# A change to a kernel

A Trainium2 kernel in raw Bass. Each change is traced through the code before it is run; then its result is given, and at the end why.

## The inputs

From the reference program:

~~~python
D_MODEL = 1024
BATCH = 1
SEQ = 256
DEPTH = 1
GRID_W = 64
CTX_LEN = 256
HEAD_DIM = 64
A_HEADS = 4
R_HEADS = 4
R_DK = 64
R_DV = 128
A_QK = A_HEADS * 2 * HEAD_DIM
A_V = A_HEADS * 2 * HEAD_DIM
R_QK = R_HEADS * R_DK
R_V = R_HEADS * R_DV
D_IN = 2 * A_QK + A_V + 2 * R_QK + 2 * R_V
D_MIX = A_V + R_V
Q_BLOCK = 128
RET_CHUNK = 128
ROPE_BASE = 10000.0
N_EXPERTS = 64
N_GROUPS = 8
TOPK_GROUPS = 4
TOP_K = 8
D_EXPERT = D_MODEL // 4
D_SHARED = D_MODEL // 4
ROUTED_SCALE = 2.5
MOE_BLOCK = 128
NORM_EPS = 1e-6
DEPTH_2 = 2
CHUNK = 64
N_EVEN = (DEPTH_2 + 1) // 2
N_ODD = DEPTH_2 // 2
DEEPNORM_ALPHA = (2.0 * DEPTH_2) ** 0.25
DEEPNORM_BETA = (8.0 * DEPTH_2) ** -0.25
D_FF = 2816
N_SUB = 3
LN_EPS = 1e-5
RMS_EPS = 1e-6
NEG_INF = -1e30
A_HEADS_2 = 8
A_HEAD_DIM = 64
A_WIDTH = A_HEADS_2 * A_HEAD_DIM
IDX_HEADS = 8
IDX_DIM = 64
TOPK_MAX = 256
SPARSE_Q_BLOCK = 32
B_HEADS = 4
B_HEAD_DIM = 128
B_WIDTH = B_HEADS * B_HEAD_DIM
CONV_K = 4
EVEN_IN = sum(EVEN_SIZES)
C_HEADS = 16
def setup_inputs(seed=0):
    out = dict(first_inputs(seed))
    for name, value in second_inputs(seed + 1).items():
        if name != "x":
            out[name + "_2"] = value
    return out
def setup_inputs(seed=0):
    import zlib
    import numpy as np
    out = dict(_drawn_inputs(seed))
    spreads = {}
    factors = {'lambda_k1': 8.0,
     'lambda_q2': 8.0,
     'mod_b_2': 3.779,
     'gdn_a_log_2': 8.0,
     'gdn_dt_bias_2': 2.959,
     'gdn_norm_g_2': 8.0,
     'mla_q_norm_g_2': 8.0,
     'mla_kv_norm_g_2': 8.0}
    for name, (base, spread) in spreads.items():
        noise = np.random.default_rng([zlib.crc32(name.encode()), seed]).standard_normal(out[name].shape)
        drawn = base * np.exp(spread * noise) if base else spread * noise
        out[name] = __import__('jax').numpy.asarray(drawn.astype(out[name].dtype))
    for name, factor in factors.items():
        out[name] = (out[name] * factor).astype(out[name].dtype)
    return out
~~~

## The kernel

This version passes the check below. Parts that the changes do not touch are left out, as marked.

~~~python
import math
from contextlib import ExitStack
import numpy as np
import concourse.bass as bass
from concourse import mybir
P = 128
D = 1024
KT = D // P
T = 256
TT = T // P
HALF = 256
N_EXP = 64
# ... lines 13 to 15 left out
SLOT = KT * HALF
# ... lines 17 to 30 left out
FFN_UNITS = D_FF // HALF
# ... lines 32 to 68 left out
def shape_constants():
# ... lines 70 to 88 left out
    for kt in range(2):
# ... lines 90 to 92 left out
    for kt in range(2):
# ... lines 94 to 117 left out
    before = np.concatenate([(kt * P + p)[:, None] < tok[None, :] for kt in range(2)], axis=1).astype(np.float32)
# ... lines 119 to 124 left out
    return {"k_before": before, "k_moe": moe, "k_heads": heads, "k_always": always, "k_dist": dist, "k_dirs": dirs, "k_chunk": chunk, "k_rot": rot}
def build(nc, A, out, h2_rows, moe_rows):
# ... lines 127 to 132 left out
    with ctx:
        sems = {}
        def S(name):
            if name not in sems:
                sems[name] = ctx.enter_context(nc.semaphore(name))
            return sems[name]
        def sb(name, shape, dt=F32):
            return ctx.enter_context(nc.sbuf_tensor(name, shape, dt))
        BIG = sb("ring", [P, 17, SLOT])
# ... lines 142 to 144 left out
        XS = sb("x_streams", [P, 2, KT, T])
        H = sb("h", [P, 2, KT, T])
        SQ = sb("squares", [P, KT, T])
        HID = sb("hidden", [P, 2, 2, T])
        SIL = sb("silu_gate", [P, 2, 2, T])
        GW = sb("expert_weight", [P, 2, T])
# ... lines 151 to 157 left out
        CS = sb("silu_c", [P, 3, KT])
        RW = sb("router_w", [P, KT, N_EXP])
        BC = sb("broadcast_params", [P, 512])
        SM = sb("small", [P, 256])
        AACC = sb("ada_acc", [P, 4, HALF])
        MC = sb("moe_const", [P, 260])
# ... lines 164 to 166 left out
        PS = ctx.enter_context(nc.psum_tensor("ps", [P, 8, 512], F32))
        IDN, ONES = K0[:, 0:128], K0[:, 128:256]
        COS, SIN, SWP = K0[:, 256:512], K0[:, 512:768], K0[:, 768:896]
        AXS = XS[:, 0]
        X = XS[:, 1]
# ... lines 172 to 184 left out
        def small(at, n=1):
# ... lines 186 to 190 left out
        def take(name, bank, full=None, free=None):
# ... lines 192 to 209 left out
        def plan(name, bank, full=None, free=None):
            return settle(take(name, bank, full, free))
        loads = []
        released = []
        def load(view, width, rel):
# ... lines 215 to 223 stand in the diff
            plan(f"pj{j}", j % 3, free=("raw_ready", j + 1))
            plan(f"sw{j}", 3 + j % 2)
        for n in range(2):
# ... lines 227 to 229 left out
        for n in range(12):
# ... lines 231 to 236 left out
            load(A["w_in"][n], SLOT, rel)
        L_ADA, L_PROJ = 0, 8
# ... lines 239 to 255 left out
        def plan_out(tag, w):
            out_loads[tag] = len(loads)
            for n in range(4):
                last_free = {"wout": ("x_ready", 1), "hout": ("residual", 2), "mout": ("residual", 5)}[tag]
                u = plan(f"{tag}{n}", 4 + n, free=last_free if n == 3 else None)
                load(w[n], SLOT, u.full)
        plan_out("wout", A["w_out"])
        plan("ms_second", 0)
        plan("router", 1, free=("router_sigmoid", 1))
# ... lines 265 to 292 left out
        CELL = {part: n for n, part in enumerate(NEED)}
# ... lines 294 to 306 left out
        def plan_units(tag, n, gate, up, down):
# ... lines 308 to 323 left out
            for kind, e in order:
                if kind == "g":
                    load(gate[e], SLOT, uses[f"{tag}_gate{e}"].full)
                elif kind == "u":
                    load(up[e], SLOT, uses[f"{tag}_up{e}"].full)
                else:
                    load(down[e], SLOT, ("units_down", unit0 + e + 1))
            unit0 += n
            ph[tag] = q
        plan("ms_third", 1)
        def plan_ffn(tag, l, s):
            plan_units(tag, FFN_UNITS, A["ffn_gate"][2 * l + s], A["ffn_up"][2 * l + s], A["ffn_down"][2 * l + s])
# ... lines 336 to 354 left out
        hyb_turn = [hyb_slots[:n].count(kind) + 1 for n, kind in enumerate(hyb_slots)]
        L_HYB = len(loads)
        for n, kind in enumerate(hyb_slots):
            turn = hyb_turn[n]
            u = plan(f"hy{n}", n % 4, free=("cin_ready", turn) if kind == "bq" else ("bz_silu", turn) if kind == "bz"
                     else ("hy_copied", 6 + turn if kind == "av" else n + 1))
            load(A["hyb_in"][n], SLOT, u.full)
# ... lines 362 to 404 left out
        plan_out("hout", A["hyb_w_out"])
# ... lines 406 to 411 left out
        for n, w in enumerate([256, 256, 160]):
            u = plan(f"ml{n}", n, free=("latent_copied", n + 1))
            load(A[f"mla_in{n}"], KT * w, u.full)
# ... lines 415 to 421 left out
        for n in range(4):
            load(A["mla_q_up"][n], 3 * 384, uses[f"mq{2 * n + 1}"].full)
# ... lines 424 to 429 left out
        for n in range(2):
            load(A["mla_kv_up"][n], 2 * 1024, uses[f"mv{2 * n + 1}"].full)
        plan_attn("mla", 16)
        plan_out("mout", A["mla_w_out"])
# ... lines 434 to 438 left out
        def slot_view(L, width, kt=KT):
            return WR[:, L % SLOTS, 0:kt * width].rearrange("p (k n) -> p k n", k=kt)
        SQ1 = ar(4096, KT, 512)
# ... lines 442 to 455 left out
        SD = AXS.rearrange("p (s k) t -> p s k t", s=2)
        ATTM = HID[:, :, :, :].rearrange("p a b t -> p (a b) t")
        RETM = U_IN[:, 4:8, :]
# ... lines 459 to 465 stand in the diff
        XG = halves(AXS) + halves(U_IN)
        XGT = [MIX[:, 4 * b:4 * b + 4, :].rearrange("p a (c n) -> p a c n", c=2) for b in range(2)]
        YB = [MR[:, 0, 0:D], MR[:, 0, D:2 * D]] + halves(SQ)
# ... lines 469 to 473 left out
        C2_EARLY = SIL[:, :, :, :].rearrange("p a b t -> p (a b t)")
# ... lines 475 to 478 left out
        BEFORE = GW
        C_SLOT, C_ROW0, C_TOK, C_J64, C_J = MC[:, 0:64], MC[:, 64:66], MC[:, 66:68], MC[:, 68:100], MC[:, 100:132]
        C_EROW = MC[0:N_EXP, 132:260]
# ... lines 482 to 510 left out
        RS_, VN, ST = SQ[:, 0:2, :].rearrange("p a t -> p (a t)"), SQ[:, 2:4, :].rearrange("p a t -> p (a t)"), SQ[:, 4:6, :].rearrange("p a t -> p (a t)")
        OT = ar(17136, 4, T)
        OSQ = ar(7680, 4, T)
        L2SQ = SQ[:, :, :]
# ... lines 515 to 568 left out
        ROOT = {n: k + 1 for k, n in enumerate(["first", "heads_a", "heads_r", "second", "third", "l2", "delta", "latent"])}
        block = ctx.enter_context(nc.Block())
        @block.sync
        def _(sp):
            for s in range(2):
                sp.dma_start(XS[:, s].rearrange("p k t -> p (k t)"), A["streams"][s]).then_inc(S("streams_in"), 16)
            sp.dma_start(K0[:, :], A["k_always"][:, :]).then_inc(S("always_in"), 16)
# ... lines 576 to 583 left out
            fetch_all(L_ADA, 20)
            fetch_all(out_loads["wout"], 4)
            def shared(name, dst, slots):
                for slot in slots:
                    wait(sp, released[18 + slot])
                sp.dma_start(dst, A[name]).then_inc(S(f"{name}_in"), 16)
            def base(q, part, *free):
# ... lines 591 to 597 left out
                if part == "down":
                    src = A["exp_down"][2 * q * P:(2 * q + 2) * P, :].rearrange("(e p) n -> p e n", e=2)
                else:
                    expert = 2 * q + (part == "up_b")
                    src = A["exp_up"][expert * P:(expert + 1) * P, :].rearrange("p (a n) -> p a n", a=2)
# ... lines 603 to 644 left out
        def _(pe):
            mm = nc.tensor.matmul
            def weights(L):
                pe.wait_ge(S(f"weights_in{L % SLOTS}"), 16 * (L // SLOTS + 1))
            def open_bank(name):
                u = uses[name]
                if u.prev is not None:
                    wait(pe, u.prev.free)
                return PS[:, u.bank]
# ... lines 654 to 681 stand in the diff
                b = open_bank(f"sw{j}")
                pe.wait_ge(S("raw_ready"), j + 1)
# ... lines 684 to 689 stand in the diff
                wide = not (j < 4 or j in (8, 9))
                b = open_bank(f"pj{j}")
                for kt in range(KT):
# ... lines 693 to 698 left out
            for n in range(2):
                L = L_PROJ + 6 + n
                weights(L)
                w = slot_view(L, HALF)
# ... lines 703 to 708 left out
            def token_values(n):
                L = L_PROJ + 8 + n // 2
                weights(L)
                w = slot_view(L, HALF)
                b = open_bank(f"vt{n}")
                for m in range(2):
                    tt = 2 * (n % 2) + m
                    for kt in range(KT):
                        last = mm(b[:, m * HALF:(m + 1) * HALF], H[:, tt // 2, kt, (tt % 2) * P:(tt % 2 + 1) * P], w[:, kt, :],
# ... lines 718 to 734 left out
            def diff_turn(u):
                pe.wait_ge(S("diff_weights"), u + 1)
                b = open_bank(f"dt{u}")
                for kb in range(4):
                    last = nc.tensor.transpose(b[:, kb * P:(kb + 1) * P], PR[:, u % 2, 0, kb * P:(kb + 1) * P], IDN)
# ... lines 740 to 764 left out
            def head_spread(names, sel, row, ready):
                wait(pe, ready)
                for n, name in enumerate(names):
# ... lines 768 to 799 left out
            def project_out(tag, k, norm=None, halves=((0, KT),), between=None, first=None):
                for a, z in halves:
                    wait(pe, ("mix_ready", k) if z == KT else first)
                    for n in range(4):
                        L = out_loads[tag] + n
                        if a == 0:
                            weights(L)
                            open_bank(f"{tag}{n}")
                        w = slot_view(L, HALF)
# ... lines 809 to 825 left out
            def feature_sum(name, src, ready, k):
                pe.wait_ge(S(ready), k)
                b = open_bank(name)
# ... lines 829 to 836 stand in the diff
                for kt in range(KT):
                    last = mm(b[:, tt * N_EXP:(tt + 1) * N_EXP], U_IN[:, kt, tt * P:(tt + 1) * P], RW[:, kt, :],
                              start=kt == 0, stop=kt == KT - 1)
            full(last, "router")
            for n in range(4):
                b = open_bank(f"h2t{n}")
                tt, half = n // 2, n % 2
                for q in range(4):
                    last = nc.tensor.transpose(b[:, q * P:(q + 1) * P], U_IN[:, 4 * half + q, tt * P:(tt + 1) * P], IDN)
                full(last, f"h2t{n}")
            pe.wait_ge(S("shared_up_in"), 16)
            for g, name in enumerate(("sh_gate", "sh_up")):
# ... lines 849 to 856 left out
            mm(b[:, 0:64], BEFORE[:, 0, 0:P], ROUTE_X[:, 0, :], start=True, stop=True)
            mm(b[:, 64:128], BEFORE[:, 0, P:2 * P], ROUTE_X[:, 0, :], start=True, stop=False)
            mm(b[:, 64:128], BEFORE[:, 1, P:2 * P], ROUTE_X[:, 1, :], start=False, stop=True)
# ... lines 860 to 864 left out
            for kt in range(KT):
                b = open_bank(f"sh_y{kt // 2}") if kt % 2 == 0 else b
                for m in range(2):
                    last = mm(b[:, (kt % 2) * T:(kt % 2 + 1) * T], SH_DOWN[:, m, kt * P:(kt + 1) * P], HID[:, 0, m, :],
# ... lines 869 to 883 left out
            for q, src in enumerate((ROUTE_G, ROUTE_D)):
                for tt in range(TT):
                    last = nc.tensor.transpose(b[0:N_EXP, q * T + tt * P:q * T + (tt + 1) * P], src[:, tt, :], IDN)
            full(last, "ov_a")
            b = open_bank("ov_b")
            for tt in range(TT):
                nc.tensor.transpose(b[0:N_EXP, tt * P:(tt + 1) * P], ROUTE_W[:, tt, :], IDN)
            for q, src in enumerate((OV_BEG, OV_END)):
                last = nc.tensor.transpose(b[0:N_EXP, T + q * P:T + (q + 1) * P], src, IDN)
# ... lines 893 to 898 left out
            def gather_in(i):
                bs = [open_bank(f"mx{i}{x}") for x in "ab"]
                pe.wait_ge(S(f"rows_in{i % LOOKAHEAD}"), 16 * (i // LOOKAHEAD + 1))
                for k in range(KT):
                    last = nc.tensor.transpose(bs[k // 4][:, (k % 4) * P:(k % 4 + 1) * P], XG[i % LOOKAHEAD][:, k * P:(k + 1) * P], IDN)
# ... lines 904 to 924 left out
            def hidden_turn(i):
                b = open_bank(f"mh{i}")
                wait(pe, uses[f"mg{i}"].free)
                h = HID[:, i % 2, 0, :].rearrange("p (n m) -> p m n", m=2)
                for m in range(2):
                    last = nc.tensor.transpose(b[:, m * P:(m + 1) * P], h[:, m, :], IDN)
                full(last, f"mh{i}")
            def down(i):
# ... lines 933 to 942 left out
                ht = HID[:, i % 2, 1, :].rearrange("p (m n) -> p m n", m=2)
# ... lines 944 to 967 left out
            for k in range(0, 8, 2):
                wait(pe, back_in(1, k))
                for k in (k, k + 1):
                    for kt in range(KT):
                        mm(y_of(kt)[:, P:2 * P], ROWS[:, 1, k, kt * P:(kt + 1) * P], IDN,
                           start=k == 0 and kt % 2 == 0, stop=k == 7 and kt % 2 == 1)
            pe.wait_ge(S("routed"), ADDED)
            for kt in range(KT):
# ... lines 976 to 982 stand in the diff
                d_at = lambda e: q.L0 + (3 * e + 4 if e < q.n - 1 else 3 * q.n - 1)
                def open_up(e):
# ... lines 985 to 989 left out
                def first_up():
                    parts = open_up(0)
                    for L, u in parts:
                        weights(L)
                    for kt in range(KT):
                        u_ready(phase, kt)
                        for L, u in parts:
                            w = slot_view(L, HALF)
# ... lines 998 to 1002 left out
                def up(e):
                    for L, u in open_up(e):
                        weights(L)
                        w = slot_view(L, HALF)
# ... lines 1007 to 1011 left out
                def down(e, banks, first=False, last_unit=False):
                    w = slot_view(d_at(e), D, 2)
                    for kt in range(2 * banks[0], 2 * banks[-1] + 2):
                        for m in range(2):
                            ins = mm(y_of(kt), w[:, m, kt * P:(kt + 1) * P], HID[:, e % 2, m, :],
                                     start=first and m == 0 and kt % 2 == 0, stop=last_unit and m == 1 and kt % 2 == 1)
                    return ins
                def hidden(e):
                    pe.wait_ge(S("hidden_ready"), q.unit0 + e + 1)
                    weights(d_at(e))
# ... lines 1022 to 1040 left out
            def layer_norm(tag, k, ytag):
                b = open_bank(f"{tag}_sum")
                c = open_bank(f"{tag}_sq")
                for n, bank in enumerate((b, c)):
# ... lines 1045 to 1051 left out
                for kt in (6, 7):
                    pe.wait_ge(S("squared_part"), 4 * k + kt - 7)
                    last = mm(c[:, 0:T], ONES, SQ[:, kt, :], start=False, stop=kt == 7)
                full(last, f"{tag}_sq")
            def u_ready(phase, kt):
                for n, (a, _) in enumerate(GROUPS):
# ... lines 1058 to 1082 left out
            def pair_up(names, L0, phase):
                banks = [open_bank(x) for x in names]
                ws = []
                for n in range(2):
                    weights(L0 + n)
                    ws.append(slot_view(L0 + n, HALF))
                for kt in range(KT):
                    u_ready(phase, kt)
                    for n, b in enumerate(banks):
# ... lines 1092 to 1097 left out
            for n, kind in enumerate(hyb_slots):
# ... lines 1099 to 1102 left out
                L = L_HYB + n
                weights(L)
                w = slot_view(L, HALF)
# ... lines 1106 to 1122 left out
            for tt in range(TT):
                last = nc.tensor.transpose(b[0:4, T + tt * P:T + (tt + 1) * P], s_beta[:, 4 * tt:4 * tt + 4], IDN)
            full(last, "gd_rows")
            for n, name in enumerate(("l2_q", "l2_k")):
# ... lines 1127 to 1129 left out
            for tt in range(TT):
                last = nc.tensor.transpose(b[:, 4 * tt:4 * tt + 4], GRW[:, tt * P:(tt + 1) * P], IDN[0:4, 0:4])
            full(last, "gd_cols")
            pe.wait_ge(S("hy_copied"), 8)
            def attention(tag, heads, score, value, probs, att, beside=None):
# ... lines 1135 to 1155 left out
                for h in range(heads):
                    pe.wait_ge(S("att_weights"), k0 + h + 1)
                    b = open_bank(f"{tag}_t{h}")
                    for kb in range(TT):
                        for qt in range(TT):
                            last = nc.tensor.transpose(b[:, kb * T + qt * P:kb * T + (qt + 1) * P],
                                                       probs[:, h % 2, qt, kb * P:(kb + 1) * P], IDN)
# ... lines 1163 to 1195 left out
            for n in range(2):
                b = open_bank(f"gd_v{n}")
                for m in range(4):
                    h, tt = 2 * n + m // 2, m % 2
                    last = nc.tensor.transpose(b[:, m * P:(m + 1) * P], QKV[:, 8 + h, tt * P:(tt + 1) * P], IDN)
                full(last, f"gd_v{n}")
            b = open_bank("gd_k0")
            for h in range(4):
                last = nc.tensor.transpose(b[:, h * P:(h + 1) * P], QKV[:, 4 + h, 0:P], IDN)
# ... lines 1205 to 1273 left out
            L = L_MLA + 2
            weights(L)
            w = slot_view(L, 160)
# ... lines 1277 to 1299 left out
            for n in range(8):
                L = L_QUP + n // 2
                weights(L)
                w = slot_view(L, 384, 3)
# ... lines 1304 to 1313 left out
            for n in range(2):
                L = L_KVUP + n
                weights(L)
                w = slot_view(L, 1024, 2)
# ... lines 1318 to 1345 left out
        def _(act):
# ... lines 1347 to 1349 left out
            def full(name):
                wait(act, uses[name].full)
                return PS[:, uses[name].bank]
# ... lines 1353 to 1375 stand in the diff
            go(s_tmp[:, 8:16], s_tmp[:, 0:8], ACT.Exp, scale=-1.0).then_inc(S("softplus_exp"), 1)
            act.wait_ge(S("lam_sums"), 1)
            go(s_e, s_e, ACT.Exp).then_inc(S("lam_exp"), 1)
            ctx_copies = 0
            for j in range(12):
                b = full(f"pj{j}")
                wide = not (j < 4 or j in (8, 9))
                if wide:
                    dst = DK[:, j - 4, 0:T] if j < 8 else RK[:, j - 10, 0:T]
                    go(dst, b[:, 0:T], ACT.Copy)
# ... lines 1386 to 1388 left out
                freed(go(RAW[:, j % 2], src, ACT.Copy), f"pj{j}")
# ... lines 1390 to 1394 left out
            def value_copy(n):
                b = full(f"vt{n}")
                dst = (DV if n < 4 else RV)[:, 2 * (n % 2):2 * (n % 2) + 2, ((n // 2) % 2) * HALF:((n // 2) % 2 + 1) * HALF]
                freed(go(dst, b.rearrange("p (a n) -> p a n", a=2), ACT.Copy), f"vt{n}")
# ... lines 1399 to 1408 left out
            def diff_copy(u):
# ... lines 1410 to 1413 left out
                freed(go(AT[:, h % 2, :, qt * P:(qt + 1) * P], b.rearrange("p (k n) -> p k n", k=4), ACT.Copy), f"dt{u}")
            def decay_exps(h):
                if h:
                    act.wait_ge(S("decay_used"), h)
                go(EF, DIST[:, 0], ACT.Exp, scale=s_logg[:, h:h + 1])
# ... lines 1419 to 1425 stand in the diff
                    decay_exps(DECAY_AT.index(u))
                value_copy(u)
                diff_copy(u)
# ... lines 1429 to 1432 left out
            go(C_ROW, C2_EARLY, ACT.Copy).then_inc(S("c_row"), 1)
            act.wait_ge(S("att_mixed"), 1)
            go(MSQ[:, 0:4, :], ATTM, ACT.Square).then_inc(S("heads_squared"), 1)
            decay_exps(3)
            root("heads_a", RR[0:4, 0:T])
            for h in range(4):
                wait(act, uses[f"ro{h}"].free)
                go(MSQ[:, 4 + h, :], RETM[:, h, :], ACT.Square).then_inc(S("heads_squared"), 1)
            root("heads_r", RR[0:4, T:2 * T])
            act.wait_ge(S("x_ready"), 1)
            go(SQ[:, :, :], X, ACT.Square).then_inc(S("squared"), 1)
            root("second", RR[:, 0:T])
            b = full("router")
            freed(go(ROUTE_S, b[:, 0:128].rearrange("p (t e) -> p t e", t=2), ACT.Sigmoid), "router")
            for n in range(4):
                tt, half = n // 2, n % 2
                b = full(f"h2t{n}")
                for kt in range(4):
                    dst = H2T[:, tt, :].rearrange("p (l k h) -> p k h l", l=8, k=8)[:, 4 * half + kt]
                    ins = go(dst, b[:, kt * P:(kt + 1) * P].rearrange("p (h l) -> p h l", l=8), ACT.Copy)
                freed(ins, f"h2t{n}")
            b = full("sh_gate")
            go(SIL[:, 0].rearrange("p a t -> p (a t)"), b, ACT.Silu).then_inc(S("silu_gate"), 1)
            b = full("ov_a")
            freed(go(OV_T[:, 0:2, :], b[0:N_EXP, :].rearrange("p (a t) -> p a t", a=2), ACT.Copy), "ov_a")
            b = full("ov_b")
            go(OV_T[:, 2, :], b[0:N_EXP, 0:T], ACT.Copy)
            freed(go(MIX[0:N_EXP, 7, 0:2], b[0:N_EXP, T:2 * T].rearrange("p (a n) -> p a n", a=2)[:, :, 0], ACT.Copy), "ov_b")
            def xt_copy(i):
# ... lines 1462 to 1464 left out
                freed(go(XGT[i % 2][:, 0:2], b.rearrange("p (a c n) -> p a c n", a=2, c=2), ACT.Copy), f"mx{i}a")
            def silu(i):
# ... lines 1467 to 1469 left out
                go(SIL[:, i % 2, 0, :], b[:, 0:HALF], ACT.Silu).then_inc(S("silu_done"), 1)
            def y_copy(i):
# ... lines 1472 to 1476 left out
                freed(go(YB[i % 4][:, 0:512], b, ACT.Copy), f"my{i}a")
# ... lines 1478 to 1485 left out
            def units(tag):
                q = ph[tag]
                for e in range(q.n):
# ... lines 1489 to 1491 left out
                    go(SIL[:, e % 2].rearrange("p a t -> p (a t)"), PS[:, uses[f"{tag}_gate{e}"].bank], ACT.Silu).then_inc(
                        S("silu_gate"), 1)
            act.wait_ge(S("x_ready"), 2)
            go(SQ[:, :, :], X, ACT.Square).then_inc(S("squared"), 1)
            root("third", RR[:, 0:T])
            def layer_norm(k, tag, ytag):
                act.wait_ge(S("centered"), 2 * k - 1)
                go(SQ[:, 0:4, :], AXS[:, 0:4, :], ACT.Square).then_inc(S("squared_part"), 1)
                wait(act, uses[f"{ytag}2"].free)
                go(SQ[:, 4:6, :], AXS[:, 4:6, :], ACT.Square).then_inc(S("squared_part"), 1)
                act.wait_ge(S("centered"), 2 * k)
                go(SQ[:, 6, :], AXS[:, 6, :], ACT.Square).then_inc(S("squared_part"), 1)
                wait(act, uses[f"{ytag}3"].free)
                go(SQ[:, 7, :], AXS[:, 7, :], ACT.Square).then_inc(S("squared_part"), 1)
# ... lines 1506 to 1509 left out
            def indexer():
                b = full("hy_ik")
                freed(go(IK, b[:, 0:T], ACT.Copy), "hy_ik")
# ... lines 1513 to 1517 left out
            for n, kind in enumerate(hyb_slots):
# ... lines 1519 to 1522 left out
                if kind == "bq":
                    if a == 0:
                        act.wait_ge(S("pads_zero"), 1)
                    freed(go(CIN[:, a:a + 2, 3:259], b, ACT.Copy), f"hy{n}")
                elif kind == "bz":
                    freed(go(BZ[:, a:a + 2, :], b, ACT.Silu), f"hy{n}")
                elif kind == "av":
                    freed(go(AV[:, :, a * P:(a + 2) * P], b, ACT.Copy), f"hy{n}")
                else:
                    freed(go({"aq": AQ, "ak": AK, "iq": IQ}[kind][:, a:a + 2, :], b, ACT.Copy), f"hy{n}")
# ... lines 1533 to 1541 left out
                if n == 13:
                    own("qkv_silu", 6)
                    go(L2SQ, QKV[:, 0:8, :], ACT.Square).then_inc(S("qk_squared"), 1)
            b = full("gd_rows")
            go(GRW, b[0:4, 0:T], ACT.Copy)
            freed(go(GRB, b[0:4, T:2 * T], ACT.Copy), "gd_rows")
            wait(act, uses["l2_k"].free)
            go(RR[0:4, :], RR[0:4, :], ACT.Sqrt).then_inc(S("rinv"), 1)
            def attention(tag, heads, logits, probs, att):
# ... lines 1551 to 1559 left out
                def pair_out(n):
                    b = full(f"{tag}_o{n}")
                    go(MIX[0:64, n, :], b[0:64, 0:T], ACT.Copy)
                    freed(go(MIX[64:128, n, :], b[64:128, T:2 * T], ACT.Copy), f"{tag}_o{n}")
                exps(0)
                exps(1)
                for h in range(heads):
# ... lines 1567 to 1572 left out
                    freed(go(att[:, h % 2].rearrange("p k t -> p (k t)"), b, ACT.Copy), f"{tag}_t{h}")
# ... lines 1574 to 1586 left out
            for l in range(7):
                for n in range(2):
# ... lines 1589 to 1591 left out
                    freed(go(GX[:, 4 * n:4 * n + 4, :].rearrange("p a t -> p (a t)"), b, ACT.Copy), f"gx{l}_{n}")
            b = full("gs_vn0")
            freed(go(VN, b, ACT.Copy), "gs_vn0")
            b = full("gs_s")
            freed(go(ST, b, ACT.Copy), "gs_s")
            b = full("gs_vn1")
            freed(go(VN, b, ACT.Copy), "gs_vn1")
            act.wait_ge(S("delta_out"), 1)
            go(OSQ, OT, ACT.Square).then_inc(S("delta_squared"), 1)
# ... lines 1601 to 1607 left out
            freed(go(CQ[:, 0:2, :], b.rearrange("p (a t) -> p a t", a=2), ACT.Copy), "ml0")
            b = full("ml1")
            go(CQ[:, 2, :], b[:, 0:T], ACT.Copy)
            freed(go(CKV[:, 0, :], b[:, T:2 * T], ACT.Copy), "ml1")
            b = full("ml2")
            go(KRAW[0:C_QK, :], b[0:C_QK, T:2 * T], ACT.Copy)
            freed(go(CKV[:, 1, :], b[:, 0:T], ACT.Copy), "ml2")
            own("latent_copied", 3)
            go(CSQ[:, 0:3, :], CQ, ACT.Square)
            go(CSQ[:, 3:5, :], CKV, ACT.Square).then_inc(S("latent_squared"), 1)
# ... lines 1618 to 1621 left out
            for n in range(8):
# ... lines 1623 to 1625 left out
                freed(go(MRAW[0:C_QK, n % 2, :], b[0:C_QK, :], ACT.Copy), f"mq{n}")
            for n in range(2):
                for m in range(4):
                    b = full(f"mk{4 * n + m}")
                    h = 8 * n + 2 * m
                    freed(go(KTT[0:DH, h:h + 2, :], b[0:DH, :].rearrange("p (a t) -> p a t", a=2), ACT.Copy),
                          f"mk{4 * n + m}")
                for tt in range(TT):
                    b = full(f"mv{2 * n + tt}")
                    freed(go(VV[:, tt, n * 512:(n + 1) * 512], b, ACT.Copy), f"mv{2 * n + tt}")
# ... lines 1636 to 1640 left out
        def _(pool):
            def spread(dst, src, name):
                pool.dma_start(dst, src.to_broadcast([P] + list(src.shape[1:]))).then_inc(S(name), 16)
            pool.dma_start(SM[:, 0:80], A["spread_small"]).then_inc(S("spread_in"), 16)
# ... lines 1645 to 1650 stand in the diff
                if k:
                    pool.wait_ge(S(f"mod_used{slot}"), k)
                pool.dma_start(MR[:, slot, :], src).then_inc(S(f"mod_in{slot}"), 16)
# ... lines 1654 to 1660 stand in the diff
            for m in range(FIRST_MODS):
                mod_load(("first", m), A["mod_w"][0, m])
            def gather(i):
# ... lines 1664 to 1673 left out
            def overflow(k, kind):
                dst, w = (OVER_UP, A["exp_up"]) if kind == "up" else (OVER_DOWN, A["exp_down"])
# ... lines 1676 to 1696 left out
            def ffn_mods(tag):
                l, j0, n = FFN_MODS[tag]
                for a in range(n):
                    mod_load((tag, a), A["mod_w"][l, j0 + a])
# ... lines 1701 to 1719 left out
            pool.dma_start(IKW[:, :, :].rearrange("p k n -> p (k n)"), A["hyb_ikw"]).then_inc(S("ikw_in"), 16)
            pool.dma_start(KCH, A["k_chunk"].rearrange("p (a n) -> p a n", a=9)).then_inc(S("chunk_in"), 16)
            pool.dma_start(HSEL[0:4], A["k_heads"].rearrange("p (a n) -> p a n", a=4)).then_inc(S("heads_in"), 16)
# ... lines 1723 to 1726 left out
            pool.dma_start(KROT, A["k_rot"][:, :]).then_inc(S("rot_in"), 16)
        @block.vector
        def _(dve):
# ... lines 1730 to 1735 left out
            def tell(ins, name, n):
                ins.then_inc(S(name), 1)
                dve.wait_ge(S(name), n)
            def full(name):
                wait(dve, uses[name].full)
                return PS[:, uses[name].bank]
            def freed(ins, name):
                tell(ins, *uses[name].free)
# ... lines 1744 to 1751 left out
            def stt(out_, a, s1, b, op0, op1):
                return V.scalar_tensor_tensor(out=out_, in0=a, scalar=s1, in1=b, op0=op0, op1=op1)
            M, AD, SU = ALU.mult, ALU.add, ALU.subtract
# ... lines 1755 to 1760 stand in the diff
            def abs_of(x):
                link(ts_(t(1), x, -1.0, M))
                tell(tt_(t(0), x, t(1), ALU.max), "softplus_abs", abs_no[0] + 1)
# ... lines 1764 to 1782 left out
            tell(ins, "lam_sums", 1)
# ... lines 1784 to 1786 left out
            for s in range(2):
                dst = SQ1[:, :, s * T:(s + 1) * T]
                dve.wait_ge(S("streams_in"), 32)
                link(tt_(dst, XS[:, s], over(RR[:, s * T:(s + 1) * T], KT), M))
            b = full("ada_col")
            bias = col("ada_b", 0, 16).unsqueeze(2).to_broadcast([P, 16, 2])
# ... lines 1793 to 1803 stand in the diff
            dve.wait_ge(S("lam_exp"), 1)
            link(tt_(s_lam, s_e[:, 1:2], s_e[:, 0:1], SU))
            lam_init = 0.8 - 0.6 * math.exp(0.0)
            link(ts_(s_lam, s_lam, -lam_init, AD))
            def mod_item(key, row, *outs):
# ... lines 1809 to 1811 left out
                for h, dst in enumerate(outs):
# ... lines 1813 to 1818 left out
            def rope(j):
# ... lines 1820 to 1831 left out
                tell(tt_(dst, dst, RTMP, AD), "roped", j + 1)
# ... lines 1833 to 1848 left out
            def diff_max(u):
# ... lines 1850 to 1854 left out
                tell(ts_(s_max[:, k:k + 2], s_max[:, k:k + 2], -0.125, M), "diff_max", u + 1)
# ... lines 1856 to 1858 left out
            def diff_weigh(u):
# ... lines 1860 to 1864 left out
                tell(stt(PR[:, u % 2, 0, :], PR[:, u % 2, 0, :], s_r[:, k:k + 1], PR[:, u % 2, 1, :], M, AD),
# ... lines 1866 to 1870 left out
            def decay_add(h):
                if h >= 2:
                    wait(dve, uses[f"ro{h - 2}"].full)
                tell(tt_(SD[:, h % 2], EF, EB, AD), "decay_used", h + 1)
            def ret_weigh(h):
# ... lines 1876 to 1879 left out
                tell(stt(flat, PS[:, b0:b0 + 2, :].rearrange("p a n -> p (a n)"), 0.125, flat, M, M), "ret_weights", h + 1)
# ... lines 1881 to 1889 left out
            link(V.tensor_copy(SEL4[0:4], IDN[0:4, 0:4].unsqueeze(2).to_broadcast([4, 4, P])))
# ... lines 1891 to 1952 left out
            rms("ms_second", NORM_EPS)
            inverse(RR[:, 0:T], "second")
            link(tt_(SQ[:, :, :], X, over(RR[:, 0:T], KT), M))
# ... lines 1956 to 1962 stand in the diff
            G8 = PICK[:, 0:128].rearrange("p (t g k) -> p t g k", t=2, g=8)
            GS = PICK[:, 128:152].rearrange("p (t k) -> p t k", t=2)
            M8 = PICK[:, 160:176].rearrange("p (t k) -> p t k", t=2)
            GM, GN = (PICK[:, 192 + 16 * a:208 + 16 * a].rearrange("p (t k) -> p t k", t=2) for a in range(2))
            dve.wait_ge(S("router_in"), 48)
# ... lines 1968 to 1988 left out
            tell(ts_(ROUTE_X, ROUTE_X, -2e38, ALU.is_le), "routed", MASKED)
# ... lines 1990 to 2006 left out
            tell(tt_(flat2(HID[:, 0]), flat2(SIL[:, 0]), b, M), "hidden_ready", 1)
# ... lines 2008 to 2018 left out
            def post(k):
# ... lines 2020 to 2031 left out
                tell(ins, "posted", k + 1)
# ... lines 2033 to 2047 left out
            tell(ins, "routed", RANKED)
# ... lines 2049 to 2053 left out
            tell(stt(OV_SEL, C_J[0:N_EXP], OV_LO, OV_TMP, ALU.is_ge, M), "routed", CHOSEN)
# ... lines 2055 to 2074 left out
            def gated(i):
                dve.wait_ge(S("silu_done"), i + 1)
                b = PS[:, uses[f"mg{i}"].bank]
                done(stt(HID[:, i % 2, 0, :], SIL[:, i % 2, 0, :], WS[:, PAIRS[i]:PAIRS[i] + 1], b[:, HALF:2 * HALF], M, M),
                     f"mg{i}")
            def ht_copy(i):
                b = full(f"mh{i}")
                done(V.tensor_copy(HID[:, i % 2, 1, :], b[:, 0:T]), f"mh{i}")
# ... lines 2083 to 2106 left out
            def units(tag):
# ... lines 2108 to 2110 left out
                for e in range(q.n):
# ... lines 2112 to 2115 left out
                    tt_(flat(HID[:, e % 2]), flat(SIL[:, e % 2]), b, M).then_inc(S("hidden_ready"), 1)
# ... lines 2117 to 2136 left out
            rms("ms_third", NORM_EPS)
# ... lines 2138 to 2150 left out
            def new_input(k, src, bias=True):
                for n, (a, z) in enumerate(GROUPS):
# ... lines 2153 to 2157 left out
                    tell(ins, "u_ready", 4 * k + n + 1)
# ... lines 2159 to 2166 left out
            def layer_norm(k, tag, ytag):
# ... lines 2168 to 2178 left out
                tell(tt_(AXS[:, 0:4], AXS[:, 0:4], over(MEAN[:, :], 4), SU), "centered", 2 * k - 1)
# ... lines 2180 to 2184 left out
                for n, src in enumerate((AXS, SQ)):
# ... lines 2186 to 2190 left out
                    tell(tt_(SUMS[n], SUMS[n], src[:, 4:6], AD), "summed", 2 * k - 1 + n)
# ... lines 2192 to 2229 left out
            for n in range(8):
# ... lines 2231 to 2237 left out
                tell(ins, "relu_used", n + 1)
# ... lines 2239 to 2265 left out
            tell(stt(gv, gv, -1.0, over(s_nega, 2), M, M), "gates", 1)
            for c in range(12):
# ... lines 2268 to 2276 left out
                if c % 2:
                    tell(ins, "conv_done", c // 2 + 1)
            for n, name in enumerate(("l2_q", "l2_k")):
# ... lines 2280 to 2294 left out
            def attention(tag, heads, logits, probs, scale, bias, ahead=None, beside=None):
                k0 = att_k0[tag]
                def soft(h):
# ... lines 2298 to 2303 left out
                    tell(ts_(s_max2[:, k:k + 2], s_max2[:, k:k + 2], -1.0, M), "att_max", k0 + h + 1)
# ... lines 2305 to 2308 left out
                for h in range(heads):
# ... lines 2310 to 2313 left out
                    tell(tt_(p_, p_, s_r2[:, k:k + 2].unsqueeze(2).to_broadcast([P, 2, T]), M), "att_weights", k0 + h + 1)
# ... lines 2315 to 2324 left out
            for n in range(2):
# ... lines 2326 to 2331 left out
                if n:
                    tell(ins, "dec_arg", 1)
# ... lines 2334 to 2350 left out
            link(V.tensor_copy(GD, over(IDN, 8)))
            link(V.tensor_copy(GU, over(IDN, 8)))
            def level_mask(l, n):
                h4 = slice(4 * n, 4 * n + 4)
                tell(tt_(GOFF[:, h4], MT[:, h4], over(KCH[:, l, :], 4), M), "inv_masked", 2 * l + n + 1)
# ... lines 2356 to 2458 left out
def tiles(w, width, starts=None):
# ... lines 2460 to 2480 left out
    out["ada_early"] = tiles(ada[:, 0:2 * D], HALF)
# ... lines 2482 to 2526 left out
~~~

## The check

Each version is built for the chip and then run in the instruction-level simulator with its race detector on. The run must end, and the outputs must be finite and agree with the reference within bounds. A version can fail by a data race, a semaphore race, a deadlock, NaN or inf, wrong values, a read of memory that it has not written, or a refusal by the build. The simulator fills memory that was never written with NaN and refuses most reads of bytes that still belong to an earlier tile.

## Change 1, to the kernel above

~~~diff
--- before.py
+++ after.py
@@ -215,9 +215,9 @@
             loads.append((view, width))
             released.append(rel)
         for n in range(4):
-            plan(f"ada_row{n}", 6 + n % 2, full=("ada_slot_done", 2 * n + 2), free=("ada_row_copied", n + 1))
+            plan(f"ada_row{n}", 6 + n % 2, full=("ada_slot_done", n + 1), free=("ada_row_copied", n + 1))
         for n in range(8):
-            load(A["ada_early"][n], SLOT, ("ada_slot_done", n + 1))
+            load(A["ada_early"][n], SLOT, ("ada_slot_done", n // 2 + 1))
         plan("ms_first", 5)
         plan("ada_col", 5)
         for j in range(12):
@@ -459,7 +459,7 @@
         MSQ = ar(13568, KT, T)
         SEL4 = ar(17664, 4, P)
         DIST = SQ[:, :, :].rearrange("p (a k) t -> p a k t", a=2)
-        ADROW = [buf[0:2, a].rearrange("p b t -> p (b t)") for buf in (SIL, HID) for a in range(2)]
+        ADROW = [[buf[64 * e:64 * e + 2, a, 0, :] for e in range(2)] for buf in (SIL, HID) for a in range(2)]
         ROWS = ar(0, 2, 8, D)
         H2T = SQ[:, :, :].rearrange("p (t a) n -> p t (a n)", t=2)
         halves = lambda x: [x[:, 4 * b:4 * b + 4, :].rearrange("p a n -> p (a n)") for b in range(2)]
@@ -654,28 +654,29 @@
             def full(ins, name):
                 ins.then_inc(S(uses[name].full[0]), 1)
             pe.wait_ge(S("always_in"), 16)
-            pe.wait_ge(S("squared"), 2)
+            pe.wait_ge(S("squared"), 1)
+            pe.wait_ge(S("squared_first"), 1)
             b = open_bank("ms_first")
             for kt in range(KT):
                 last = mm(b[:, :], ONES, SQ1[:, kt, :], start=kt == 0, stop=kt == KT - 1)
             full(last, "ms_first")
             pe.wait_ge(S("silu_c"), 1)
-            for n in range(8):
-                L = L_ADA + n
-                if n % 2 == 0:
-                    b = open_bank(f"ada_row{n // 2}")
-                weights(L)
-                w = slot_view(L, HALF)
+            for n in range(4):
+                b = open_bank(f"ada_row{n}")
+                weights(L_ADA + 2 * n)
+                weights(L_ADA + 2 * n + 1)
+                w = [slot_view(L_ADA + 2 * n + e, HALF) for e in range(2)]
                 for kt in range(KT):
-                    last = mm(b[0:2, (n % 2) * HALF:(n % 2 + 1) * HALF], CS[:, 0:2, kt], w[:, kt, :],
-                              start=kt == 0, stop=kt == KT - 1)
-                last.then_inc(S("ada_slot_done"), 1)
+                    for e in range(2):
+                        last = mm(b[64 * e:64 * e + 2, 0:HALF], CS[:, 0:2, kt], w[e][:, kt, :], start=kt == 0, stop=kt == KT - 1)
+                full(last, f"ada_row{n}")
             b = open_bank("ada_col")
             for q in range(16):
                 if q % 4 == 0:
                     pe.wait_ge(S("ada_row_copied"), q // 4 + 1)
-                last = nc.tensor.transpose(b[:, 2 * q:2 * q + 2], ADROW[q // 4][:, (q % 4) * P:(q % 4 + 1) * P],
-                                           IDN[0:2, 0:2])
+                e = (q // 2) % 2
+                last = nc.tensor.transpose(b[:, 2 * q:2 * q + 2], ADROW[q // 4][e][:, (q % 2) * P:(q % 2 + 1) * P],
+                                           IDN[64 * e:64 * e + 2, 64 * e:64 * e + 2])
             full(last, "ada_col")
             pe.wait_ge(S("h_ready"), 1)
             def swap(j):
@@ -684,6 +685,8 @@
                 full(mm(b[:, 0:T], SWP, RAW[:, j % 2], start=True, stop=True), f"sw{j}")
             for j in range(12):
                 L = L_PROJ + j // 2
+                if j == 4:
+                    pe.wait_ge(S("h_ready"), 2)
                 if j % 2 == 0:
                     weights(L)
                 w = slot_view(L, HALF)[:, :, (j % 2) * P:(j % 2 + 1) * P]
@@ -829,8 +832,8 @@
                 for kt in range(KT):
                     last = mm(b[:, 0:T], ONES, src[:, kt, :], start=kt == 0, stop=kt == KT - 1)
                 full(last, name)
-            feature_sum("ms_second", SQ, "squared", 3)
-            pe.wait_ge(S("h_ready"), 2)
+            feature_sum("ms_second", SQ, "squared", 2)
+            pe.wait_ge(S("h_ready"), 3)
             pe.wait_ge(S("router_in"), 48)
             b = open_bank("router")
             for tt in range(TT):
@@ -976,7 +979,7 @@
                 last = nc.tensor.transpose(y_of(kt)[:, 0:P], ROWS[:, 0, 0, kt * P:(kt + 1) * P], IDN)
                 if kt % 2:
                     full(last, f"moe_r{kt // 2}")
-            feature_sum("ms_third", SQ, "squared", 4)
+            feature_sum("ms_third", SQ, "squared", 3)
             def units(tag, phase, norm):
                 q = ph[tag]
                 g_at = lambda e: q.L0 + (0 if e == 0 else 3 * e - 1)
@@ -1353,23 +1356,24 @@
             def freed(ins, name):
                 ins.then_inc(S(uses[name].free[0]), 1)
             act.dma_start(COLS[:, :], A["cols"]).then_inc(S("cols_in"), 16)
-            act.dma_start(SQ[:, :, :].rearrange("p a t -> p (a t)"), A["k_dist"][:, :]).then_inc(S("dist_in"), 16)
-            act.dma_start(RW[:, :, :].rearrange("p k n -> p (k n)"), A["router"]).then_inc(S("router_in"), 16)
-            act.dma_start(BEFORE[:, :, :].rearrange("p a n -> p (a n)"), A["k_before"][:, :]).then_inc(S("router_in"), 16)
-            act.dma_start(MC[:, :], A["k_moe"][:, :]).then_inc(S("router_in"), 16)
             act.wait_ge(S("cols_in"), 16)
             c0 = PARAMS["c"][0]
             go(CS[:, :, :], COLS[:, c0:c0 + 24].rearrange("p (j k) -> p j k", j=3), ACT.Silu).then_inc(S("silu_c"), 1)
             act.wait_ge(S("streams_in"), 32)
-            for s in range(2):
-                go(SQ1[:, :, s * T:(s + 1) * T], XS[:, s], ACT.Square).then_inc(S("squared"), 1)
+            go(SQ1[:, :, 0:T], XS[:, 0], ACT.Square).then_inc(S("squared"), 1)
             def root(name, ap):
                 act.wait_ge(S("recip"), ROOT[name])
                 go(ap, ap, ACT.Sqrt).then_inc(S("rinv"), 1)
             root("first", RR[:, :])
             for n in range(4):
                 b = full(f"ada_row{n}")
-                freed(go(ADROW[n], b[0:2, :], ACT.Copy), f"ada_row{n}")
+                for e in range(2):
+                    ins = go(ADROW[n][e], b[64 * e:64 * e + 2, 0:HALF], ACT.Copy)
+                freed(ins, f"ada_row{n}")
+            act.dma_start(SQ[:, :, :].rearrange("p a t -> p (a t)"), A["k_dist"][:, :]).then_inc(S("dist_in"), 16)
+            act.dma_start(RW[:, :, :].rearrange("p k n -> p (k n)"), A["router"]).then_inc(S("router_in"), 16)
+            act.dma_start(BEFORE[:, :, :].rearrange("p a n -> p (a n)"), A["k_before"][:, :]).then_inc(S("router_in"), 16)
+            act.dma_start(MC[:, :], A["k_moe"][:, :]).then_inc(S("router_in"), 16)
             act.wait_ge(S("c_row_in"), 16)
             go(C_ROW, C_ROW, ACT.Silu).then_inc(S("c_row"), 1)
             act.wait_ge(S("softplus_abs"), 1)
@@ -1419,7 +1423,7 @@
                 go(EB, DIST[:, 1], ACT.Exp, scale=s_logg[:, 4 + h:5 + h]).then_inc(S("decay_exp"), 1)
             act.wait_ge(S("dist_in"), 16)
             act.wait_ge(S("logg"), 1)
-            act.wait_ge(S("h_ready"), 1)
+            act.wait_ge(S("h_ready"), 2)
             diff_exp(0)
             for u in range(8):
                 if u in DECAY_AT:
@@ -1645,6 +1649,7 @@
             pool.dma_start(BC[:, 0:256], A["spread_lambda"]).then_inc(S("spread_in"), 16)
             pool.dma_start(POSC[:, :], A["position_cols"]).then_inc(S("spread_in"), 16)
             spread(POSI[:, :], A["positions_2"][0:1, :], "spread_in")
+            pool.wait_ge(S("ada_slot_done"), 3)
             spread(C_ROW, A["c_row"], "c_row_in")
             def mod_load(key, src):
                 slot, k = mod_at[key]
@@ -1654,7 +1659,7 @@
             for a in range(ADA_LATE):
                 mod_load(("ada", a), A["ada_late"][a])
                 if a == 1:
-                    pool.wait_ge(S("h_ready"), 1)
+                    pool.wait_ge(S("h_ready"), 2)
                     pool.dma_start(DIRS[:, :, :, :].rearrange("p a b t -> p (a b t)"), A["k_dirs"][:, :]).then_inc(
                         S("dirs_in"), 16)
                     spread(C2_EARLY, A["c2_row"], "c2_row_in")
@@ -1755,6 +1760,8 @@
             def inverse(ap, name):
                 V.reciprocal(ap, ap).then_inc(S("recip"), 1)
                 dve.wait_ge(S("rinv"), ROOT[name])
+            dve.wait_ge(S("streams_in"), 32)
+            tell(V.tensor_tensor(SQ1[:, :, T:2 * T], XS[:, 1], XS[:, 1], ALU.mult), "squared_first", 1)
             dve.wait_ge(S("cols_in"), 16)
             dve.wait_ge(S("spread_in"), 16 * 4)
             t = lambda k: s_tmp[:, 8 * k:8 * k + 8]
@@ -1793,11 +1800,11 @@
             freed(tt_(MODE[:, :, :], b[:, 0:32].rearrange("p (q j) -> p q j", j=2), bias, AD), "ada_col")
             g = col("norm1_g", 0, 8).unsqueeze(2).to_broadcast([P, 8, 2])
             link(stt(MODE[:, 8:16, :], MODE[:, 8:16, :], 1.0, g, AD, M))
-            for s in range(2):
+            for turn, s in enumerate((1, 0)):
                 for kt in range(KT):
                     ins = ts_(H[:, s, kt, :], SQ1[:, kt, s * T:(s + 1) * T], MODE[:, 8 + kt, 1 - s:2 - s], M,
                               MODE[:, kt, 1 - s:2 - s], AD)
-            tell(ins, "h_ready", 1)
+                tell(ins, "h_ready", turn + 1)
             log1p_exp(1)
             link(ts_(t(0), b_dec, 0.0, ALU.min))
             tell(stt(s_logg, t(6), -2.0, t(0), M, AD), "logg", 1)
@@ -1956,7 +1963,7 @@
             link(stt(sc2, MODA[:, 16:24], 1.0, col("norm2_g", 0, 8), AD, M))
             for kt in range(KT):
                 ins = ts_(U_IN[:, kt, :], SQ[:, kt, :], sc2[:, kt:kt + 1], M, MODA[:, 8 + kt:9 + kt], AD)
-            tell(ins, "h_ready", 2)
+            tell(ins, "h_ready", 3)
             dve.wait_ge(S("router_sigmoid"), 1)
             link(tt_(ROUTE_SEL, ROUTE_S, over(b_rbias, 2), AD))
             PICK = HID[:, 1].rearrange("p a t -> p (a t)")
~~~

### Trace

1. Hunks in order.
 - Plan: `ada_row{n}` full becomes `ada_slot_done` n+1; the eight early loads release at n//2+1.
 - `ADROW`: pairs of [2, 256] views at partitions 0 and 64 of SIL and HID.
 - PE: waits `squared` 1 and `squared_first` 1; ada matmuls interleave two column positions in bank 6 or 7; transposes into bank 5 take partitions 0 or 64. A wait on `h_ready` 2 is added at j == 4. Later waits are renumbered: `squared` 2 and 3, `h_ready` 3.
 - ACT: one square instead of two; two copies per ada row; four DMAs (SQ, RW, GW, MC) move after the ada copies; `h_ready` 2 before `diff_exp(0)`.
 - Pool: `ada_slot_done` 3 before the C_ROW spread; `h_ready` 2 before DIRS and C2_EARLY.
 - DVE: squares stream 1 itself; H is produced as stream 1, then stream 0, with an `h_ready` increment each; the later one tells 3.

2. Ada row counts. Row n=0 waits for loads 0 and 1, runs kt 0..7 with e 0 and 1, and `full(last, ...)` increments `uses[name].full[0]`, which is `ada_slot_done`, to 1. Row 2 makes 3 and row 3 makes 4. Consumers wait for n+1, so row 3 waits for 4. Load 0 and load 1 release at 1; loads 6 and 7 release at 4. Both slots of a pair have been read by then, because the last matmul is e=1, kt=7 and matmuls complete in program order. The counts agree.

3. Do the two open groups in one bank clear each other? Outputs are `b[0:2, 0:HALF]` and `b[64:66, 0:HALF]`. At kt=0 both carry start. The Trainium skill's PSUM page gives the zero region as bank × quadrants written: quadrant 0 for one, quadrant 2 for the other. Neither clears the other's bits. Different column tiles may also use one bank at once. Both contract the full 128 partitions, so they are one row span. Width is 256 of 512 fp32 columns, and start partition 64 is a legal column position. This closes.

4. Copies. ACT copies `b[64*e:64*e+2, 0:HALF]` to `buf[64*e:64*e+2, a, 0, :]`, both [2, 256] on matching partitions. Only the e=1 copy increments `ada_row_copied`; ScalarE is strict FIFO, and the e=0 copy precedes it. Every element later transposed is written: each view is 256 wide, read as chunks 0:128 and 128:256.

5. Transpose indexing. q=0,1: row 0, e=0, load 0. q=2,3: row 0, e=1, load 1. q=6: row 1, e=1, chunk 0, so column 3·256 = 768 = 6·128. q=15: row 3, e=1, chunk 1, column 1920. The column mapping matches the old one. The identity is `IDN[64:66, 64:66]`, ones on the diagonal, starting on the same partition as the data, so the operands fit.

6. Do those transposes collide? q=1 contracts over partitions 0:2 and q=2 over 64:66, both writing bank 5, all quadrants, two columns each, with no wait between them. The PSUM page says different row tiles must not access one bank at the same time, and that such writes collide or give silently wrong sums at one or two columns. On hardware this is a real exposure at q=1/2, 5/6, 9/10 and 13/14; at q=3/4 the wait concerns ACT and does not by itself order PE against PE. The destination columns are disjoint, and both instructions sit in one TensorE queue, whose matmuls start and complete in program order. Whether the check's race detector judges one engine's row tiles is not shown. This stays open as the main risk.

7. Squares. Stream 0 is ACT's `SQ1[:, :, 0:T]`, stream 1 is DVE's `SQ1[:, :, T:2 * T]`, disjoint. DVE waits `streams_in` 32 first. PE waits both semaphores before reading all 512 columns. `squared` then goes 1, 2, 3, matching `feature_sum` with 2 and 3. Both tensor inputs are the same SBUF view, so no quadrant mismatch arises. DVE overwrites SQ1 only after `rinv`, itself after `ms_first`.

8. Could the Pool wait deadlock? Row 2 in bank 6 needs `ada_row_copied` 1, so ACT must pass `root("first")`, which needs DVE's `recip`. DVE needs `spread_in` 64: spread_small, spread_lambda, position_cols and POSI, all four issued before the new Pool wait. ACT waits `c_row_in` only after all four ada copies. The printed chain is acyclic. PE reaches row 2 from SP-loaded weights and `silu_c`, which need nothing from Pool.

9. Moved DMAs. SQ is read as DIST after `dist_in` 16; RW, BEFORE and MC readers wait `router_in` 48. All are issued by ACT before its own `dist_in` wait. Printed earlier code uses SQ1, not SQ, so the later landing overwrites nothing visible.

10. H order. `enumerate((1, 0))` produces stream 1 with MODE column 0 at `h_ready` 1, then stream 0 with column 1 at 2. Narrow j=0..3 run after 1; their operand lines are left out, but X is `XS[:, 1]` and the wide tiles, which carry both streams, start at j=4 behind 2. Values and later projections follow j=4. The next tell, 3, matches the router's wait.

11. Who may now overwrite SQ1 while stream 0 is still being modulated? ACT's `RAW[:, j % 2]` copy for j=0 can start after `h_ready` 1, while DVE reads `SQ1[:, kt, 0:T]`. RAW's address is in left-out lines, so this cannot be settled. DVE's own rope writes follow its own final tell. DIRS, C2_EARLY and diff_exp were all moved to 2; C2_EARLY over SIL is therefore also behind `ada_col`, which read ADROW.

12. Weighing. Counts, shapes, zero regions and the wait chain hold. Two exposures remain: the unwaited change of row tile in bank 5, and RAW's unseen placement. Neither is certain under the check. The riskiest new access is the transpose from partition 64 into bank 5; its ordering rests on the single TensorE queue ending at `full(last, "ada_col")`. The forecast is a pass with moderate confidence, a race being the alternative.

Verdict before the run: it passes the check (chance of passing: 62 in 100).

### Result

The version failed with a data race.

~~~text
PsumBankConflict: PSUM bank conflict (core 0): PE WRITE(ps) and the earlier PE WRITE(ps) both use PSUM bank 5, partitions 0-31, and nothing orders them: the earlier instruction is PE instruction #74 and engine PE is only synchronized with PE instructions through #40. PSUM collision: two Tensor Engine matmuls from different row tiles (stationary operands at SBUF partitions 0 and 64, tiling mode 32x128) write the same PSUM bank quadrant (partitions 0-127 and 0-127) without ordering. The PE array runs different row tiles of one tiling mode concurrently; on trn2 this is NRT error 1004 (PSUM_COLLISION) at 4 or more fp32 columns per matmul and silently wrong sums at 1-2 columns.
Prior Instruction I-839 :  PE Matmult out=[dt.float32@ps_set+2562:[[4096, 128], [1, 2]]] in=[dt.float32@always_set:[[896, 2], [1, 2]], dt.float32@silu_gate_set+128:[[1024, 2], [1, 128]]] start_tensor_calc=True stop_tensor_calc=True is_transpose=True tile_size=(32, 128) tile_position=(0, 0) 
Current Instruction I-840 :  PE Matmult out=[dt.float32@ps_set+2564:[[4096, 128], [1, 2]]] in=[dt.float32@always_set+57408:[[896, 2], [1, 2]], dt.float32@silu_gate_set+65536:[[1024, 2], [1, 128]]] start_tensor_calc=True stop_tensor_calc=True is_transpose=True tile_size=(32, 128) tile_position=(64, 0) 
~~~

## Trying a fix

Step 6 found it: transposes I-839 and I-840, from SBUF partitions 0 and 64 of `silu_gate`, are different row tiles writing bank 5; PE is synchronized only through #40. A repair that keeps both row tiles writing bank 5 needs a completion wait or an explicit drain wherever the row tile changes; grouping by `e` leaves one change.

~~~diff
--- before.py
+++ after.py
@@ -672,7 +672,10 @@
                 full(last, f"ada_row{n}")
             b = open_bank("ada_col")
-            for q in range(16):
+            for q in [4 * r + 2 * half + m for half in range(2) for r in range(4) for m in range(2)]:
                 if q % 4 == 0:
                     pe.wait_ge(S("ada_row_copied"), q // 4 + 1)
+                if q == 2:
+                    last.then_inc(S("ada_slot_done"), 1)
+                    pe.wait_ge(S("ada_slot_done"), 5)
                 e = (q // 2) % 2
                 last = nc.tensor.transpose(b[:, 2 * q:2 * q + 2], ADROW[q // 4][e][:, (q % 2) * P:(q % 2 + 1) * P],
~~~

The eight transposes from partition 0 run first. The last, q = 13, raises `ada_slot_done` from 4 to 5, and PE waits for 5 before q = 2, so the row tiles are ordered. No semaphore is added. The printed waits on it count at most 4, and the fifth increment follows `ada_row_copied` 4, hence the four they count. The unseen placement of `RAW` against `SQ1` remains the main risk, so a pass is likely but not certain. Chance of passing: 83 in 100.

The patched version passed the check.

The pass confirms that one completion wait at the only remaining change of row tile cures the fault for the simulator's check; the patched version was not run on a chip. Both column tiles of the change stay. Given up is an overlap: the transposes from partition 64 now follow the copies of all four ada rows. The forecast's worry over `RAW` rested on left-out lines, and the run reported no race there.

## Why change 1 failed

The rule that decides the case is on the PSUM page of the Trainium skill: different row tiles may not access one PSUM bank at the same time, and software must order them. Disjoint columns and one issuing queue do not help. Before the change every transpose into `ada_col` read `ADROW` and `IDN` from partition 0, so all were one row tile and needed no wait between them.

A chip is exposed too: the page reports silently wrong sums at 1-2 columns. These exact transposes were not run there.

The trace in hindsight. Step 6 met the fault at q=1/2 and quoted the rule, then left it open with "Whether the check's race detector judges one engine's row tiles is not shown". Step 12 made "the single TensorE queue" the closing order. The page it cited says software must synchronise row tiles, and it reports the collision between two TensorE writes, although they come from one queue. The printed `64 * e` with output in one bank was enough to forecast the failure.

The list of places was also short. The start partition changes at q=1/2, 3/4, 5/6, 7/8, 9/10, 11/12 and 13/14, seven times. Step 6 named five. At 3/4, 7/8 and 11/12 the wait on `ada_row_copied` orders PE after an ACT copy; that copy does not wait for the preceding transpose, so those are exposed as well.

Step 11's question about RAW overwriting SQ1 named no fault. The patched version keeps that `h_ready` split.

To carry over. When a change moves matmul or transpose operands to another SBUF start partition, list the row tile of each consecutive PE write into the same bank and quadrant. Where it changes between row tiles of one tiling mode, require a wait on completion of the earlier write or an explicit drain, or give each row tile its own bank, since queue order and disjoint columns do not suffice.
